# A change to a kernel

A Trainium2 kernel in Tile for eight cores. Each change is traced through the code before it is run; then its result is given, and at the end why.

## The inputs

From the reference program:

~~~python
D_MODEL = 2048
BATCH = 1
SEQ = 256
DEPTH = 1
N_MEM = 256
CONV_WIDTH = D_MODEL // 2
CONV_K = 3
HG_HEADS = 8
HG_KEY_DIM = 128
HG_VAL_DIM = D_MODEL // 2 // HG_HEADS
HG_FWIDTH = HG_HEADS * HG_KEY_DIM
HG_VWIDTH = HG_HEADS * HG_VAL_DIM
HG_CHUNK = 64
LOG_TINY = 1e-30
MEM_HEADS = 4
MEM_HEAD_DIM = D_MODEL // 2 // MEM_HEADS
MEM_WIDTH = MEM_HEADS * MEM_HEAD_DIM
BRANCH_WIDTH = D_MODEL // 2
N_BRANCH = 3
FFN_DIM = 256 * (-(-8 * D_MODEL // (3 * 256)))
RMS_EPS = 1e-6
IN_SPLITS = [CONV_WIDTH, CONV_WIDTH, CONV_WIDTH,
             HG_FWIDTH, HG_FWIDTH, HG_VWIDTH, HG_VWIDTH,
             MEM_WIDTH,
             D_MODEL, D_MODEL, D_MODEL]
N_IN = sum(IN_SPLITS)
kernel_name = 'hybrid_conv_hgrn2_memxattn_block'
_drawn_inputs = setup_float32
def setup_float32(seed: int = 0) -> dict:
    key = jax.random.key(0)
    ks = jax.random.split(key, 20)
    def nrm(k, shape, scale):
        return jax.random.normal(k, shape, jnp.float32) * scale
    def gain(k):
        return 1.0 + nrm(k, (DEPTH, D_MODEL), 0.02)
    return {
        'x': nrm(ks[0], (BATCH, SEQ, D_MODEL), 1.0),
        'mem': nrm(ks[1], (BATCH, N_MEM, D_MODEL), 1.0),
        'w_in': nrm(ks[2], (DEPTH, D_MODEL, N_IN), D_MODEL ** -0.5),
        'conv_mix_w': nrm(ks[3], (DEPTH, CONV_K, CONV_WIDTH), CONV_K ** -0.5),
        'hg_lower_bounds': nrm(ks[4], (DEPTH, HG_FWIDTH), 0.1),
        'hg_norm_w': 1.0 + nrm(ks[5], (DEPTH, HG_VWIDTH), 0.02),
        'w_mem_kv': nrm(ks[6], (DEPTH, D_MODEL, 2 * MEM_WIDTH), D_MODEL ** -0.5),
        'w_branch': nrm(ks[7], (DEPTH, N_BRANCH, BRANCH_WIDTH, D_MODEL), BRANCH_WIDTH ** -0.5),
        'w_out': nrm(ks[8], (DEPTH, D_MODEL, D_MODEL), D_MODEL ** -0.5),
        'norm_mix_pre': gain(ks[9]),
        'norm_mix_post': gain(ks[10]),
        'norm_mem': gain(ks[11]),
        'norm_ffn_pre': gain(ks[12]),
        'norm_ffn_post': gain(ks[13]),
        'w_ffn_up': nrm(ks[14], (DEPTH, D_MODEL, 2 * FFN_DIM), D_MODEL ** -0.5),
        'conv_ffn_w': nrm(ks[15], (DEPTH, CONV_K, FFN_DIM), CONV_K ** -0.5),
        'conv_ffn_b': nrm(ks[16], (DEPTH, FFN_DIM), 0.01),
        'w_ffn_down': nrm(ks[17], (DEPTH, FFN_DIM, D_MODEL), FFN_DIM ** -0.5),
    }
def setup_float32(seed=0):
    import zlib
    import numpy as np
    out = dict(_drawn_inputs(seed))
    spreads = {}
    factors = {'hg_norm_w': 27.154,
     'norm_mix_post': 3.478,
     'norm_mem': 8.0,
     'norm_ffn_pre': 3.504,
     'norm_ffn_post': 16.631,
     'conv_ffn_b': 24.296}
    for name, (base, spread) in spreads.items():
        noise = np.random.default_rng([zlib.crc32(name.encode()), seed]).standard_normal(out[name].shape)
        drawn = base * np.exp(spread * noise) if base else spread * noise
        out[name] = __import__('jax').numpy.asarray(drawn.astype(out[name].dtype))
    for name, factor in factors.items():
        out[name] = (out[name] * factor).astype(out[name].dtype)
    return out
def setup_inputs():
    return {k: jnp.asarray(v).astype(jnp.bfloat16) for k, v in setup_float32(0).items()}
~~~

## The kernel

This version passes the check below. Parts that the changes do not touch are left out, as marked.

~~~python
import numpy as np
import concourse.bass as bass
from concourse import mybir
from concourse.libnrt import CoreAddress, get_dma_mask_from_physical
F32 = mybir.dt.float32
BF = mybir.dt.bfloat16
U8 = mybir.dt.uint8
ACTF = mybir.ActivationFunctionType
ALU = mybir.AluOpType
AX = mybir.AxisListType
ALL = ("core_a", "core_b", "hbm")
GROUPS = [list(range(8))]
# ... lines 13 to 15 left out
def input_shard_spec():
    return {
        "mem": (None, ALL, None),
# ... lines 19 to 23 left out
        "conv_ffn_w": (None, None, ALL),
        "conv_ffn_b": (None, ALL),
        "w_ffn_down": (None, ALL, None),
    }
def _consts():
    import ml_dtypes
    p = np.arange(128)
    ident = np.eye(128, dtype=np.float32)
    ones = np.full((128, 128), 1.0 / 128, np.float32)
    cb = np.concatenate([ident, ones], 1).astype(ml_dtypes.bfloat16)
    blk = (p[:, None] // 8 == p[None, :] // 8).astype(np.float32) / 2048.0
    blk4 = (p[:, None] // 4 == p[None, :] // 4).astype(np.float32) / 2048.0
    blk = np.concatenate([blk4, blk], 1)
    j, i = p[:, None], p[None, :]
    masks = []
    for w in (64, 32, 16, 8, 4, 2):
        m = (j // (2 * w) == i // (2 * w)) & (j % (2 * w) < w) & (i % (2 * w) >= w)
# ... lines 41 to 48 stand in the diff
    out = outs[0]
    cb_np, blk_np, mk_np = _consts()
    d_cb = nc.inline_tensor(cb_np, name="c_idones")
    d_blk = nc.inline_tensor(blk_np, name="c_blk")
    d_mk = nc.inline_tensor(mk_np, name="c_masks")
    pid = SP.snap(SP.partition_id())
    hd = SP.snap(pid // 2)
    parity = SP.snap(pid % 2)
    w_in = ins["w_in"][0]
    w_mkv = ins["w_mem_kv"][0]
    w_up = ins["w_ffn_up"][0]
    w_br = ins["w_branch"][0]
    w_out = ins["w_out"][0]
    w_dn = ins["w_ffn_down"][0]
# ... lines 63 to 69 stand in the diff
        pp = st.enter_context(tc.psum_pool(name="pp", bufs=8))
        st.enter_context(tc.manual_schedule(engines={mybir.EngineType.PE, mybir.EngineType.Activation, mybir.EngineType.DVE}))
        def ps(shape, dt=F32):
# ... lines 73 to 93 stand in the diff
        GP.memset(stf[:], 0.0)
        GP.memset(fo[:], 1.0)
        GP.memset(sc[:], 0.0)
        GP.memset(u[:, 0:2], 0.0)
        def cvec(val, nm):
            t = cp.tile([128, 1], F32, name=nm)
            V.memset(t[:], val)
            return t
        epst, two50, ln50, mhalf = cvec(EPS, "epst"), cvec(2.0 ** -50, "two50"), cvec(-50.0 * LN2, "ln50"), cvec(-0.5, "mhalf")
        zero = cvec(0.0, "zero")
# ... lines 104 to 111 stand in the diff
                                  reason="few bulk loads in flight")
            bulk.append(i)
        def chunk(name):
            return wp.tile([128, 16, 256], BF, name=name, tag="w")
        def cols(name, src, off):
            t = chunk(name)
            r = src[:, bass.ds(off, 256)].rearrange("(k p) n -> p k n", p=128)
            for h in range(2):
# ... lines 120 to 144 stand in the diff
            t = cp.tile([128, 256], BF, name="r_" + name)
            src = ins[name][0:1, :].rearrange("o (g c) -> o g c", g=8).to_broadcast([16, 8, 256])
            SP.dma_start(out=t[:], in_=src)
            gains[name] = t
        xres = cp.tile([128, 2, 256], BF, name="xres")
        for t in range(2):
            SP.dma_start(out=xres[:, t, :],
                         in_=ins["x"][0, bass.ds(pid * 16 + 128 * t, 16), :].rearrange("t (g c) -> (t g) c", g=8))
        wBr = []
        for b in range(3):
            t = chunk("wBr%d" % b) if b != 1 else wBr[0]
            o = 8 if b == 1 else 0
            load(t[:, o:o + 8, :], w_br[b].rearrange("(k p) n -> p k n", p=128))
            wBr.append(t)
        wO = chunk("wO")
# ... lines 160 to 190 stand in the diff
        kT = cp.tile([128, 2, 256], BF, name="kT")
        qT = cp.tile([128, 2, 256], BF, name="qT")
        yr = [cp.tile([128, 8, 256], BF, name="yr%d" % b) for b in range(3)]
        mixr = [cp.tile([128, 8, 256], BF, name="mixr%d" % t) for t in range(2)]
        h2r = [cp.tile([128, 8, 16, 16], BF, name="h2r%d" % t) for t in range(2)]
        mT = xp.tile([128, 8, 16, 32], BF, name="mT", tag="x8")
        hold = tc.collective(replica_groups=GROUPS, sems=13, shared_outs=[
            t[:] for t in [mT, rF, rI, rQ, rG, rV, rCB, rCC, rCV, kT, qT] + yr + mixr + h2r])
        cc = hold.__enter__()
        def pair_send(slot, sends, arrive):
            sem = cc.sems[slot]
            for arm in tc.SwitchCoreId([mybir.EngineType.Pool], n=128):
                phys = arm.pa.phys
                for dst, src, j in sends(phys % 2):
                    to = CoreAddress.from_physical(phys - phys % 2 + j)
                    cc.remote_dma(dst, src, remote_sem=sem, pid=to.pnc, routing_id=to.rid,
                                  dma_engine_mask=get_dma_mask_from_physical(phys, phys - phys % 2 + j))
            cc.wait_inc(sem, 32, acquire=[t for t in arrive])
        def halves(e, even, odd):
            return lambda par: [((odd if par else even)[:], e[:, j, :], j) for j in range(2)]
        junk = big([128, 2048], BF, "junk")
        def trans(src, dst, gain, h, t, eng):
            pt = ps([128, 8, 128], BF)
            for k in range(8):
                kk = 8 * h + k
                PE.transpose(pt[:, k, :], src[:, t, 128 * kk:128 * (kk + 1)], ident)
            if eng is V:
                V.tensor_tensor(dst[:, 8 * h:8 * h + 8, 128 * t:128 * (t + 1)], pt[:],
                                gain[:, 8 * h:8 * h + 8].unsqueeze(2).to_broadcast([128, 8, 128]), ALU.mult)
            else:
# ... lines 221 to 232 stand in the diff
        trans(xin, hT, gx, 1, 0, V)
        ssm = cp.tile([128, 1], F32, name="ssm")
        rm = cp.tile([128, 1], F32, name="rm")
# ... lines 236 to 241 stand in the diff
        S.activation(rm[:], rm[:], ACTF.Exp, scale=-0.5)
# ... lines 243 to 258 stand in the diff
                            gm.rearrange("p (q k) -> p k q", q=4)[:, k, :].unsqueeze(1).to_broadcast([128, 32, 4]),
                            ALU.mult)
# ... lines 261 to 270 stand in the diff
        V.reciprocal(lb[:, 2:3], lb[:, 1:2])
        V.tensor_tensor(lb[:, 3:4], lb[:, 1:2], lb[:, 2:3], ALU.mult)
        V.tensor_tensor(lb[:, 4:5], lb[:, 3:4], lb[:, 3:4], ALU.subtract)
        V.tensor_scalar(lb[:, 4:5], lb[:, 4:5], 0.0, 1.0, ALU.max, ALU.min)
        V.tensor_scalar(lb[:, 5:6], lb[:, 4:5], TINY, None, ALU.add)
        V.tensor_scalar(lb[:, 6:7], lb[:, 4:5], -1.0, 1.0, ALU.mult, ALU.add)
        V.tensor_tensor(lb[:, 7:8], lb[:, 5:6], lb[:, 6:7], ALU.add)
        def proj2(w, rhs):
            p = ps([128, 2, 256])
            for c in range(2):
                for k in range(16):
                    PE.matmul(p[:, c, :], lhsT=w[:, k, 128 * c:128 * c + 128], rhs=rhs(k), start=(k == 0), stop=(k == 15))
            return p
        def xk(k):
            return hT[:, k, :]
        def scaled(p, dt):
            e = big([128, 2, 256], dt, "e") if dt == F32 else t2.tile([128, 2, 256], dt, name="e")
            V.tensor_tensor(e[:], p[:], Rx[:].unsqueeze(1).to_broadcast([128, 2, 256]), ALU.mult)
            return e
        p1 = proj2(wP1, xk)
        pr = ps([128, 256])
        PE.matmul(pr[:], lhsT=onesf[:], rhs=dg[:].rearrange("p a b -> p (a b)"), start=True, stop=True)
        Rx = cp.tile([128, 256], F32, name="Rx")
        S.copy(Rx[:], pr[:])
        e1 = scaled(p1, F32)
        pair_send(0, halves(e1, rF, rI), [rF[:], rI[:]])
        p2 = proj2(wP2, xk)
        e2 = scaled(p2, BF)
        pair_send(1, halves(e2, rQ, rG), [rQ[:], rG[:]])
        def t1(nm, shape=(128, 256), dt=F32):
            return tp.tile(list(shape), dt, name=nm)
        def silu_a(z):
            zc = t2.tile([128, 256], F32, name="zc", tag="f1", bufs=4)
            V.tensor_scalar(zc[:], z, -40.0, None, ALU.max)
            S.activation(zc[:], zc[:], ACTF.Exp, scale=-1.0)
            S.activation(zc[:], zc[:], ACTF.Ln, bias=1.0)
            S.activation(zc[:], zc[:], ACTF.Exp, scale=-1.0)
            return zc
        ef, Lf, l2, sg, kt, lf, bt = [t1(n) for n in ("ef", "Lf", "l2", "sg", "kt", "lf", "bt")]
        V.tensor_scalar(ef[:], rF[:], -75.0, None, ALU.max)
        S.activation(ef[:], ef[:], ACTF.Exp, scale=-1.0)
        S.activation(Lf[:], ef[:], ACTF.Ln, bias=two50[:], scale=2.0 ** -50)
        S.activation(l2[:], ef[:], ACTF.Ln, bias=lb[:, 7:8], scale=lb[:, 5:6])
        V.scalar_tensor_tensor(lf[:], l2[:], -50.0 * LN2, Lf[:], ALU.add, ALU.subtract)
        for c in range(2):
            s = slice(128 * c, 128 * c + 128)
            V.tensor_tensor_scan(bt[:, s], lf[:, s], zero[:].to_broadcast([128, 128]), 0.0, ALU.add, ALU.add)
        S.activation(sg[:], Lf[:], ACTF.Exp, bias=ln50[:], scale=-1.0)
        odd = lf[:].rearrange("p (n h) -> p n h", h=2)[:, :, 1]
# ... lines 320 to 329 stand in the diff
            xv = X[:, l, :].rearrange("p (n h w) -> p n h w", h=2, w=w)
            ref = bv[:, :, 0, w - 1:w].to_broadcast([128, nb, w])
            V.tensor_tensor(xv[:, :, 0, :], ref, bv[:, :, 0, :], ALU.subtract)
            V.tensor_tensor(xv[:, :, 1, :], bv[:, :, 1, :], ref, ALU.subtract)
        def pair_gram(l, w):
            def vw(t):
                return t.rearrange("p (n h w) -> p n h w", h=2, w=w)
            xv, gv = vw(X[:, l, :]), vw(G[:, l, :])
# ... lines 338 to 344 stand in the diff
            decay(l, LW[l])
        V.tensor_scalar(X[:, 6, 0:128], bt[:, 0:128], -1.0, bt[:, 127:128], ALU.mult, ALU.add)
        V.tensor_copy(X[:, 6, 128:256], bt[:, 128:256])
        S.activation(X[:, 4:7, :], X[:, 4:7, :], ACTF.Exp)
# ... lines 349 to 377 stand in the diff
            p = ps([128, 2, 128], BF)
            for t in range(2):
                PE.transpose(p[:, t, :], src[:, 128 * t:128 * t + 128], ident)
            S.copy(dst[:], p[:])
        tok_major(rIb, vt)
        sct = t1("sct", (128, 128), BF)
        for l0 in range(0, 8, 2):
            pg = ps([128, 2, 2, 128])
            for l in (l0, l0 + 1):
                if l == 7:
                    PE.matmul(pg[:, 1, 0, :], lhsT=G[:, 6, 0:128], rhs=G[:, 6, 128:256], start=True, stop=True)
                    continue
                for c in range(2):
                    s = slice(128 * c, 128 * c + 128)
                    if l < 6:
                        PE.matmul(pg[:, l - l0, c, :], lhsT=G[:, l, s], rhs=G[:, l, s], start=True, stop=True)
                    else:
                        PE.matmul(pg[:, 0, c, :], lhsT=qb[:, 1, s], rhs=qb[:, 0, s], start=True, stop=True)
            for l in (l0, l0 + 1):
# ... lines 397 to 403 stand in the diff
            sl = slice(128 * tok, 128 * tok + 128)
            p = ps([128, 128])
            for k in range(16):
                PE.matmul(p[:], lhsT=wG[b][:, k, 128 * c:128 * c + 128], rhs=hT[:, k, sl], start=(k == 0), stop=(k == 15))
            V.tensor_tensor(zg[:, b, c, :], p[:], Rx[:, sl], ALU.mult)
        zg0 = tp.tile([128, 3, 2, 128], F32, name="zg")
        gate(zg0, 0, 0, 0)
        pscs = []
        for t in range(2):
            psc = ps([128, 256])
            for c in range(2):
                PE.matmul(psc[:], lhsT=qT[:, c, 128 * t:128 * t + 128], rhs=kT[:, c, :], start=(c == 0), stop=(c == 1))
            pscs.append(psc)
        gate(zg0, 0, 1, 0)
        pes = []
        for t in range(2):
            mx = t2.tile([128, 1], F32, name="mx")
            V.reduce_max(mx[:], pscs[t][:], axis=AX.X)
            V.tensor_scalar(mx[:], mx[:], -1.0 / 16, None, ALU.mult)
            pe_ = t2.tile([128, 256], F32, name="pe_", tag="f1", bufs=4)
            sm = t2.tile([128, 1], F32, name="sm")
            S.activation(pe_[:], pscs[t][:], ACTF.Exp, bias=mx[:], scale=1.0 / 16, accum_out=sm[:])
            pes.append((pe_, sm))
        po = ps([128, 256])
        PE.matmul(po[:, 0:128], lhsT=vt[:, 0, :], rhs=sc[:, 0, :], start=True, stop=True)
        PE.matmul(po[:, 128:256], lhsT=vt[:, 0, :], rhs=sct[:], start=True, stop=False)
        PE.matmul(po[:, 128:256], lhsT=vt[:, 1, :], rhs=sc[:, 1, :], start=False, stop=True)
        osq = t1("osq", dt=BF)
        S.activation(osq[:], po[:], ACTF.Square)
# ... lines 433 to 443 stand in the diff
            V.reciprocal(sm[:], sm[:])
            pb = t2.tile([128, 256], BF, name="pb", tag="hb", bufs=3)
            V.tensor_scalar(pb[:], pe_[:], sm[:], None, ALU.mult)
            pbs.append(pb)
        V.tensor_tensor(ro[:], ro[:], sgg[:], ALU.mult)
        yb = t1("yb", dt=BF)
        V.scalar_tensor_tensor(yb[:], po[:], par[:, 36:37], ro[:], ALU.mult, ALU.mult)
        def gather_y(b, src):
# ... lines 452 to 468 stand in the diff
                PE.transpose(ptp[:, m, 128 * t:128 * t + 128], pbs[t][:, 128 * m:128 * m + 128], ident)
        S.copy(pT[:], ptp[:])
        gate(zg0, 2, 0, 0)
        pym = ps([128, 256])
        for m in range(2):
            PE.matmul(pym[:], lhsT=mv[:, m, :], rhs=pT[:, m, :], start=(m == 0), stop=(m == 1))
        ym = t1("ym", dt=BF)
# ... lines 476 to 484 stand in the diff
                sizes=dict(S=8, t=16, g=8, c=256))
            cc.wait_inc(cc.sems[slot], n, acquire=[rr])
        def sum_parts(rr):
            pm = ps([128, 256])
            for r in range(8):
                PE.matmul(pm[:], lhsT=ident, rhs=rr[:, r, :], start=(r == 0), stop=(r == 7))
            return pm
        def rstd_a(v):
            sq = t2.tile([128, 256], BF, name="sqj", tag="hb", bufs=3)
            ss = t2.tile([128, 1], F32, name="ssq")
            S.activation(sq[:], v, ACTF.Square, accum_out=ss[:])
            return ss
        def rstd_b(ss):
            pr = ps([128, 1])
            PE.matmul(pr[:], lhsT=blk[:, 1, :], rhs=ss[:], start=True, stop=True)
            r = t2.tile([128, 1], F32, name="rsd")
# ... lines 501 to 507 stand in the diff
            for b in (1, 0, 2):
                for k in range(8):
                    w = wBr[b][:, (8 if b == 1 else 0) + k, 128 * c:128 * c + 128]
                    PE.matmul(pb_[:, b, :], lhsT=w, rhs=yr[b][:, k, ts], start=(k == 0), stop=(k == 7))
            pr = t2.tile([128, 3, 128], F32, name="mpr")
            V.scalar_tensor_tensor(pr[:], gt[t][:, :, c, :], 1.0, pb_[:], ALU.add, ALU.mult)
            V.tensor_tensor(pr[:, 0, :], pr[:, 0, :], pr[:, 1, :], ALU.add)
            V.tensor_tensor(mg[:, c, :], pr[:, 0, :], pr[:, 2, :], ALU.add)
        def mix_out(mg):
            part = big([128, 2048], BF, "part")
            pos = []
            for n in range(4):
                po_ = ps([128, 512])
                PE.matmul(po_[:], lhsT=mg[:, 0, :], rhs=wOv[:, 0, 512 * n:512 * n + 512], start=True, stop=False)
                pos.append(po_)
            for n in range(4):
                PE.matmul(pos[n][:], lhsT=mg[:, 1, :], rhs=wOv[:, 1, 512 * n:512 * n + 512], start=False, stop=True)
                if n % 2 == 0:
                    S.mul(part[:, 512 * n:512 * n + 512], pos[n][:], 0.5)
                else:
                    V.tensor_scalar(part[:, 512 * n:512 * n + 512], pos[n][:], 0.5, None, ALU.mult)
            return part
        def chain1(t, part):
# ... lines 531 to 536 left out
            m = t2.tile([128, 256], F32, name="rsm", tag="f1", bufs=4)
            V.scalar_tensor_tensor(m[:], pm[:], r[:], gains["norm_mix_post"][:], ALU.mult, ALU.mult)
            V.tensor_tensor(x1[:, t, :], m[:], xres[:, t, :], ALU.add)
            ss2 = rstd_a(x1[:, t, :])
            yield
            r2 = rstd_b(ss2)
            h2 = t2.tile([128, 256], BF, name="h2", tag="hb", bufs=3)
            V.scalar_tensor_tensor(h2[:], x1[:, t, :], r2[:], gains["norm_ffn_pre"][:], ALU.mult, ALU.mult)
            yield
            pt = ps([128, 2, 128], BF)
            for c in range(2):
                PE.transpose(pt[:, c, :], h2[:, 128 * c:128 * c + 128], ident)
            hs = t2.tile([128, 8, 2, 16], BF, name="hs")
            V.tensor_copy(hs[:, :, 0, :], pt[:, 0, :].rearrange("p (t g) -> p g t", g=8))
            S.copy(hs[:, :, 1, :], pt[:, 1, :].rearrange("p (t g) -> p g t", g=8))
            n = cc.remote_dma_broadcast_einops(
                h2r[t][:].rearrange("p r k t -> p r (k t)"), hs[:].rearrange("p g c t -> p (g c t)"),
                remote_sem=cc.sems[10 + t], repeat="R p f -> S p R f")
            cc.wait_inc(cc.sems[10 + t], n, acquire=[h2r[t][:]])
            yield
        mg0 = t2.tile([128, 2, 128], BF, name="mg")
        merge_c(0, 0, mg0)
        merge_c(0, 1, mg0)
        psf = ps([128, 64], BF)
        PE.transpose(psf[:], stf[:], ident[0:64, 0:64])
        fpar = cp.tile([128, 64], F32, name="fpar")
# ... lines 563 to 623 stand in the diff
            send_parts(part, ffnr[:, t, :, :], t)
            yield
            pm = sum_parts(ffnr[:, t, :, :])
            ss = rstd_a(pm[:])
            yield
            r = rstd_b(ss)
            m = t2.tile([128, 256], F32, name="rsm", tag="f1", bufs=4)
            V.scalar_tensor_tensor(m[:], pm[:], r[:], gains["norm_ffn_post"][:], ALU.mult, ALU.mult)
            fo_ = t2.tile([128, 256], BF, name="fin", tag="hb", bufs=3)
            V.tensor_tensor(fo_[:], m[:], x1[:, t, :], ALU.add)
            n = cc.remote_dma_broadcast_einops(fr[:, t, :, :], fo_[:], remote_sem=cc.sems[2 + t], repeat="R p f -> S p R f")
            cc.wait_inc(cc.sems[2 + t], n, acquire=[fr[:, t, :, :]])
            SP.dma_start(out=out[0, 128 * t:128 * t + 128, :].rearrange("(R t) (g c) -> (t g) R c", R=8, g=8),
                         in_=fr[:, t, :, :])
            yield
        up_half(0, lambda i: next(ch1) if i in (3, 5, 7, 9) else None)
        hold.__exit__(None, None, None)
        hold = tc.collective(replica_groups=GROUPS, sems=4, shared_outs=[ffnr[:], fr[:]])
        cc = hold.__enter__()
        c20 = chain2(0, down_half(0))
        next(c20)
        up_half(1, lambda i: next(c20) if i in (3, 5) else None)
        c21 = chain2(1, down_half(1))
        for _ in range(3):
            next(c21)
        hold.__exit__(None, None, None)
~~~

## The check

Each version is built for the chip and then run in the instruction-level simulator with its race detector on. The run must end, and the outputs must be finite and agree with the reference within bounds. A version can fail by a data race, a semaphore race, a deadlock, NaN or inf, wrong values, a read of memory that it has not written, or a refusal by the build. The simulator fills memory that was never written with NaN and refuses most reads of bytes that still belong to an earlier tile. Tile gives a tile its slot at its first write; tiles of one tag take their slots in the order in which the code first writes them, while other ready work may be reordered; a deadlock over slots is found when the kernel is built. The race detector takes semaphore waits and drains, with what follows from them, as order. Queue order serves between TensorE's matmuls and transposes, except in the row-tile case below; on another engine it does not order a compute instruction's write after an earlier compute instruction's read, whatever the distance. It also counts as data races, when nothing orders them, two engines on one PSUM bank and 32-partition quadrant, reads included; two matmuls from different row tiles of one tiling mode into one bank and quadrant; and two Pool instructions in which different Q7 cores both read or both write the same 16 partitions, the cores being counted from each operand's start partition. A wait on an engine's compute instruction covers its earlier compute instructions. Most reads of SBUF or PSUM bytes last written under another tensor's name are refused, padding included.

## Change 1, to the kernel above

~~~diff
--- before.py
+++ after.py
@@ -41,8 +41,7 @@
         masks.append(m)
     masks.append((j // 2 == i // 2) & (j <= i))
     mk = np.stack(masks, 1).astype(np.uint8)
-    mk = np.repeat(mk[:, :, None, :], 2, axis=2)
-    return cb, blk.astype(np.float32), np.ascontiguousarray(mk.reshape(128, 7 * 256))
+    return cb, blk.astype(np.float32), np.ascontiguousarray(mk.reshape(128, 7 * 128))
 def kernel(tc, ins, outs):
     nc = tc.nc
     V, S, PE, GP, SP = nc.vector, nc.scalar, nc.tensor, nc.gpsimd, nc.sync
@@ -63,7 +62,7 @@
     import contextlib
     with contextlib.ExitStack() as st:
         cp = st.enter_context(tc.sbuf_pool(name="cp", bufs=1))
-        wp = st.enter_context(tc.sbuf_pool(name="wp", bufs=7))
+        wp = st.enter_context(tc.sbuf_pool(name="wp", bufs=9))
         xp = st.enter_context(tc.sbuf_pool(name="xp", bufs=2))
         tp = st.enter_context(tc.sbuf_pool(name="tp", bufs=1))
         t2 = st.enter_context(tc.sbuf_pool(name="t2", bufs=2))
@@ -73,21 +72,28 @@
             return pp.tile(shape, dt, name="ps", tag="ps")
         def big(shape, dt, nm):
             return tp.tile(shape, dt, name=nm, tag="rr", bufs=3)
-        stgA = cp.tile([32, 128], BF, name="stgA")
-        S.dma_start(out=stgA[0:16, :], in_=ins["norm_mix_pre"][0].rearrange("(k p) -> k p", p=128))
+        warm = cp.tile([128, 512], BF, name="warm")
+        V.memset(warm[:], 0.0)
+        def keep_warm(n, w=512):
+            p = ps([128, 512])
+            for _ in range(n):
+                PE.matmul(p[:, 0:w], lhsT=warm[:, 0:128], rhs=warm[:, 0:w], start=True, stop=True)
+        keep_warm(8)
         idones = cp.tile([128, 256], BF, name="idones")
         S.dma_start(out=idones[:], in_=d_cb[:, :])
         ident, ones = idones[:, 0:128], idones[:, 128:256]
+        stgA = cp.tile([16, 128], BF, name="stgA")
+        S.dma_start(out=stgA[:], in_=ins["norm_mix_pre"][0].rearrange("(k p) -> k p", p=128))
         S.preload_act_table_set("natural_log_exp_and_others")
-        S.dma_start(out=stgA[16:32, :], in_=ins["norm_mem"][0].rearrange("(k p) -> k p", p=128))
         blk = cp.tile([128, 2, 128], F32, name="blk")
-        masks = cp.tile([128, 7, 2, 128], U8, name="masks")
+        masks = cp.tile([128, 7, 128], U8, name="masks")
         stg = cp.tile([64, 128], BF, name="stg")
         stf = cp.tile([64, 128], BF, name="stf")
-        fo = tp.tile([128, 2, 256], F32, name="fo")
+        fo = tp.tile([128, 2, 256], F32, name="fo", tag="fo")
         sc = tp.tile([128, 2, 128], BF, name="sc")
         u = tp.tile([128, 258], F32, name="u")
         GP.memset(stg[:], 0.0)
+        GP.dma_start(out=stg[16:32, :], in_=ins["norm_mem"][0].rearrange("(k p) -> k p", p=128))
         GP.dma_start(out=stg[35:36, :], in_=ins["hg_lower_bounds"][:, :])
         GP.dma_start(out=stg[32:35, :], in_=ins["conv_mix_w"][0])
         GP.dma_start(out=stg[36:37, :], in_=ins["hg_norm_w"][:, :])
@@ -104,8 +110,12 @@
         onesf = cp.tile([128, 128], F32, name="onesf")
         V.memset(onesf[:], 1.0)
         bulk = []
-        def load(dst, src):
+        def load(dst, src, after=None):
             i = SP.dma_start(out=dst, in_=src)
+            if after is not None:
+                tc.add_manual_dep(i.ins, after.ins.name,
+                                  mybir.DependencyInfo(mybir.DependencyClass.Sync, mybir.DependencyReason.DATA),
+                                  reason="behind an exchange")
             if len(bulk) >= 3:
                 tc.add_manual_dep(i.ins, bulk[-3].ins.name,
                                   mybir.DependencyInfo(mybir.DependencyClass.Sync, mybir.DependencyReason.DATA),
@@ -120,25 +130,28 @@
                 load(t[:, 8 * h:8 * h + 8, :], r[:, 8 * h:8 * h + 8, :])
             return t
         xin = xp.tile([128, 2, 2048], BF, name="xin", tag="x8")
-        load(xin[:, 0, :], ins["x"][0, 0:128, :])
-        memo = cp.tile([128, 512], BF, name="memo")
-        SP.dma_start(out=memo[:], in_=ins["mem"][0].rearrange("t (q c) -> (t q) c", q=4))
-        load(xin[:, 1, :], ins["x"][0, 128:256, :])
+        memo = tp.tile([128, 512], BF, name="memo", tag="m1")
+        for t in range(2):
+            for h in range(2):
+                load(xin[:, t, 1024 * h:1024 * h + 1024], ins["x"][0, 128 * t:128 * t + 128, 1024 * h:1024 * h + 1024])
+            if t == 0:
+                SP.dma_start(out=memo[:], in_=ins["mem"][0].rearrange("t (q c) -> (t q) c", q=4))
         SP.dma_start(out=blk[:].rearrange("p a b -> p (a b)"), in_=d_blk[:, :])
         wP1 = cols("wP1", w_in, hd * 256 + parity * 1024 + 4096)
         wP2 = cols("wP2", w_in, hd * 256 + parity * 3072 + 3072)
+        wP5 = cols("wP5", w_in, hd * 256 + parity * 1024 + 1024)
         wP3 = cols("wP3", w_mkv, hd * 256 + parity * 1024)
         wP4 = cols("wP4", w_in, (1 - parity) * 7168 + hd * 256)
-        wP5 = cols("wP5", w_in, hd * 256 + parity * 1024 + 1024)
-        SP.dma_start(out=masks[:].rearrange("p a b c -> p (a b c)"), in_=d_mk[:, :])
+        SP.dma_start(out=masks[:].rearrange("p a c -> p (a c)"), in_=d_mk[:, :])
         wG = [cols("wG0", w_in, pid * 256 + 8192)]
-        for i in range(3):
-            SP.dma_start(out=stf[5 * i:5 * i + 5, :],
-                         in_=ins["conv_ffn_w"][0][i, 0:640].rearrange("(k p) -> k p", p=128))
+        cw, cbias = ins["conv_ffn_w"][0], ins["conv_ffn_b"]
+        for i, c0 in enumerate((0, 128, 256, 448, 576)):
+            SP.dma_start(out=stf[3 * i:3 * i + 3, :], in_=cw[:, c0:c0 + 128])
+        SP.dma_start(out=stf[15:18, 0:64], in_=cw[:, 384:448])
         wG.append(cols("wG1", w_in, pid * 256 + 8192 + 2048))
-        SP.dma_start(out=stf[15:18, 0:64], in_=ins["conv_ffn_w"][0][:, 640:704])
-        SP.dma_start(out=stf[18:23, :], in_=ins["conv_ffn_b"][0, 0:640].rearrange("(k p) -> k p", p=128))
-        SP.dma_start(out=stf[23:24, 0:64], in_=ins["conv_ffn_b"][0:1, 640:704])
+        SP.dma_start(out=stf[18:21, :], in_=cbias[0, 0:384].rearrange("(k p) -> k p", p=128))
+        SP.dma_start(out=stf[21:23, :], in_=cbias[0, 448:704].rearrange("(k p) -> k p", p=128))
+        SP.dma_start(out=stf[23:24, 0:64], in_=cbias[0:1, 384:448])
         wG.append(cols("wG2", w_in, pid * 256 + 8192 + 4096))
         gains = {}
         for name in ("norm_mix_post", "norm_ffn_pre", "norm_ffn_post"):
@@ -160,31 +173,6 @@
         wOv = wO[:].rearrange("p a b -> p (a b)").rearrange("p (k n) -> p k n", k=2)
         for k in range(2):
             load(wOv[:, k, :], w_out[128 * k:128 * (k + 1), :])
-        upr = w_up.rearrange("(k p) n -> p k n", p=128)
-        def up_load(dst, c0, n):
-            for h in range(2):
-                load(dst[:, 8 * h:8 * h + 8, :], upr[:, 8 * h:8 * h + 8, bass.ds(pid * 704 + c0, n)])
-        wU0, wU1, wU2, wU3 = [chunk("wU%d" % i) for i in range(4)]
-        wU4 = cp.tile([128, 16, 384], BF, name="wU4")
-        up_load(wU2[:, :, 0:192], 512, 192)
-        load(wU2[:, :, 192:256], upr[:, :, bass.ds(pid * 704 + 5632 + 640, 64)])
-        up_load(wU0, 0, 256)
-        up_load(wU3, 5632, 256)
-        up_load(wU1, 256, 256)
-        up_load(wU4, 5632 + 256, 384)
-        wUt = []
-        for t_ in (wU0, wU1, wU2, wU3):
-            wUt += [t_[:, :, 0:128], t_[:, :, 128:256]]
-        wUt += [wU4[:, :, 128 * i:128 * i + 128] for i in range(3)]
-        wD = []
-        for c in range(3):
-            t = chunk("wD%d" % c)
-            tv = t[:].rearrange("p a b -> p (a b)").rearrange("p (k n) -> p k n", k=2)
-            for k in range(2):
-                r0 = 256 * c + 128 * k
-                n = min(128, 704 - r0)
-                load(tv[0:n, k, :], w_dn[r0:r0 + n, :])
-                wD.append(tv[:, k, :])
         rF = cp.tile([128, 256], F32, name="rF")
         rI = cp.tile([128, 256], F32, name="rI")
         rQ, rG, rV, rCB, rCC, rCV = [cp.tile([128, 256], BF, name="r" + n) for n in ("Q", "G", "V", "CB", "CC", "CV")]
@@ -221,12 +209,11 @@
                 for k in range(8):
                     kk = 8 * h + k
                     S.activation(dst[:, kk, 128 * t:128 * (t + 1)], pt[:, k, :], ACTF.Copy, scale=gain[:, kk:kk + 1])
-        pstA = ps([128, 32], BF)
-        PE.transpose(pstA[:], stgA[:], ident[0:32, 0:32])
-        gx = cp.tile([128, 32], F32, name="gx")
+        pstA = ps([128, 16], BF)
+        PE.transpose(pstA[:], stgA[:], ident[0:16, 0:16])
+        gx = cp.tile([128, 16], F32, name="gx")
         V.tensor_copy(gx[:], pstA[:])
-        gm = gx[:, 16:32]
-        hT = cp.tile([128, 16, 256], BF, name="hT")
+        hT = tp.tile([128, 16, 256], BF, name="hT", tag="hT")
         ssx = cp.tile([128, 2], F32, name="ssx")
         S.activation(junk[:], xin[:, 0, :], ACTF.Square, accum_out=ssx[:, 0:1])
         trans(xin, hT, gx, 0, 0, V)
@@ -236,6 +223,7 @@
         S.activation(junk[:, 0:512], memo[:], ACTF.Square, accum_out=ssm[:])
         S.activation(junk[:], xin[:, 1, :], ACTF.Square, accum_out=ssx[:, 1:2])
         trans(xin, hT, gx, 0, 1, V)
+        trans(xin, hT, gx, 1, 1, V)
         prm = ps([128, 1])
         PE.matmul(prm[:], lhsT=blk[:, 0, :], rhs=ssm[:], start=True, stop=True)
         S.activation(rm[:], prm[:], ACTF.Ln, bias=epst[:])
@@ -243,16 +231,17 @@
         rt = cp.tile([128, 2], F32, name="rt")
         S.activation(rt[:], ssx[:], ACTF.Ln, bias=epst[:], scale=1.0 / 2048)
         S.activation(rt[:], rt[:], ACTF.Exp, scale=-0.5)
-        trans(xin, hT, gx, 1, 1, S)
-        mnb = cp.tile([128, 512], BF, name="mnb")
+        mnb = tp.tile([128, 512], BF, name="mnb", tag="m2")
         V.tensor_scalar(mnb[:], memo[:], rm[:], None, ALU.mult)
-        dg = tp.tile([128, 2, 128], F32, name="dg")
-        for t in range(2):
-            V.tensor_scalar(dg[:, t, :], ident, rt[:, t:t + 1], None, ALU.mult)
+        pst = ps([128, 64], BF)
+        PE.transpose(pst[:], stg[:], ident[0:64, 0:64])
+        par = cp.tile([128, 64], F32, name="par")
+        V.tensor_copy(par[:], pst[:])
+        gm = par[:, 16:32]
         pmt = ps([128, 4, 128], BF)
         for k in range(4):
             PE.transpose(pmt[:, k, :], mnb[:, 128 * k:128 * k + 128], ident)
-        ms = cp.tile([128, 16, 32], BF, name="ms")
+        ms = tp.tile([128, 16, 32], BF, name="ms", tag="m3")
         for k in range(4):
             V.tensor_tensor(ms[:].rearrange("p (q k) t -> p k t q", q=4)[:, k, :, :],
                             pmt[:].rearrange("p k (t q) -> p k t q", q=4)[:, k, :, :],
@@ -261,10 +250,9 @@
         n_ = cc.remote_dma_broadcast_einops(mT[:].rearrange("p r k t -> p r (k t)"), ms[:].rearrange("p k t -> p (k t)"),
                                             remote_sem=cc.sems[12], repeat="R p f -> S p R f")
         cc.wait_inc(cc.sems[12], n_, acquire=[mT[:]])
-        pst = ps([128, 64], BF)
-        PE.transpose(pst[:], stg[:], ident[0:64, 0:64])
-        par = cp.tile([128, 64], F32, name="par")
-        V.tensor_copy(par[:], pst[:])
+        dg = tp.tile([128, 2, 128], F32, name="dg")
+        for t in range(2):
+            V.tensor_scalar(dg[:, t, :], ident, rt[:, t:t + 1], None, ALU.mult)
         lb = cp.tile([128, 8], F32, name="lb")
         V.tensor_tensor(lb[:, 0:1], par[:, 35:36], par[:, 35:36], ALU.subtract)
         S.activation(lb[:, 1:2], lb[:, 0:1], ACTF.Exp)
@@ -320,10 +308,10 @@
         fov = fo[:].rearrange("p a (n h) -> p a n h", h=2)
         S.activation(fov[:, 0, :, 1], odd, ACTF.Exp)
         S.activation(fov[:, 1, :, 1], odd, ACTF.Exp, scale=-1.0)
-        p3 = proj2(wP3, lambda k: mT[:, :, k, :])
+        p5 = proj2(wP5, xk)
         zq = silu_a(rQ[:])
         X = tp.tile([128, 7, 256], F32, name="X", tag="X")
-        G = t1("G", (128, 7, 256), BF)
+        G = tp.tile([128, 7, 256], BF, name="G", tag="G")
         def decay(l, w):
             nb = 128 // w
             bv = bt[:].rearrange("p (n h w) -> p n h w", h=2, w=w)
@@ -338,7 +326,11 @@
             V.tensor_tensor(gv[:, :, 0, :], xv[:, :, 0, :], vw(kt[:])[:, :, 0, :], ALU.mult)
             V.tensor_tensor(gv[:, :, 1, :], xv[:, :, 1, :], vw(qt[:])[:, :, 1, :], ALU.mult)
         LW = (64, 32, 16, 8, 4, 2)
-        for l in range(4):
+        decay(0, 64)
+        decay(1, 32)
+        e5 = scaled(p5, BF)
+        pair_send(4, halves(e5, rCC, rCV), [rCC[:], rCV[:]])
+        for l in (2, 3):
             decay(l, LW[l])
         S.activation(X[:, 0:4, :], X[:, 0:4, :], ACTF.Exp)
         for l in range(4, 6):
@@ -349,29 +341,32 @@
         V.scalar_tensor_tensor(kt[:], ef[:], lb[:, 6:7], sg[:], ALU.mult, ALU.mult)
         qt = t1("qt")
         V.scalar_tensor_tensor(qt[:], rQ[:], 128.0 ** -0.5, zq[:], ALU.mult, ALU.mult)
+        p3 = proj2(wP3, lambda k: mT[:, :, k, :])
         e3 = t2.tile([128, 2, 256], BF, name="e")
         S.copy(e3[:], p3[:])
         pair_send(2, lambda p: [(rV[:], e3[:, j, :], j) if p else
                                 (kT[:].rearrange("p a b -> p (a b)"), e3[:].rearrange("p a b -> p (a b)"), j)
                                 for j in range(2)], [kT[:], rV[:]])
-        for l in range(4):
-            pair_gram(l, LW[l])
+        GP.tensor_tensor(u[:, 2:258], rCV[:], rCC[:], ALU.mult)
+        cv = t1("cv")
+        cu = t1("cu")
+        for i in range(3):
+            GP.tensor_tensor((cu if i else cv)[:], u[:, i:i + 256], par[:, 32 + i:33 + i].to_broadcast([128, 256]), ALU.mult)
+            if i:
+                GP.tensor_tensor(cv[:], cv[:], cu[:], ALU.add)
+        for l in range(7):
+            pair_gram(l, LW[l] if l < 6 else 128)
         p4 = proj2(wP4, xk)
+        rIb = t1("rIb", dt=BF)
+        S.copy(rIb[:], rI[:])
+        qb = t1("qb", (128, 2, 256), BF)
+        V.tensor_tensor(qb[:, 0, :], qt[:], fo[:, 0, :], ALU.mult)
+        V.tensor_tensor(qb[:, 1, :], kt[:], fo[:, 1, :], ALU.mult)
+        zs = silu_a(rG[:])
         e4 = scaled(p4, BF)
         pair_send(3, lambda p: [(rCB[:], e4[:, j, :], j) if p else
                                 (qT[:].rearrange("p a b -> p (a b)"), e4[:].rearrange("p a b -> p (a b)"), j)
                                 for j in range(2)], [qT[:], rCB[:]])
-        for l in range(4, 7):
-            pair_gram(l, LW[l] if l < 6 else 128)
-        qb = t1("qb", (128, 2, 256), BF)
-        V.tensor_tensor(qb[:, 0, :], qt[:], fo[:, 0, :], ALU.mult)
-        V.tensor_tensor(qb[:, 1, :], kt[:], fo[:, 1, :], ALU.mult)
-        rIb = t1("rIb", dt=BF)
-        S.copy(rIb[:], rI[:])
-        zs = silu_a(rG[:])
-        p5 = proj2(wP5, xk)
-        e5 = scaled(p5, BF)
-        pair_send(4, halves(e5, rCC, rCV), [rCC[:], rCV[:]])
         vt = t1("vt", (128, 2, 128), BF)
         mv = t1("mv", (128, 2, 128), BF)
         def tok_major(src, dst):
@@ -397,7 +392,7 @@
                 if l == 7:
                     S.copy(sct[:], pg[:, 1, 0, :])
                 else:
-                    V.copy_predicated(sc[:], masks[:, l, :, :], pg[:, l - l0, :, :])
+                    V.copy_predicated(sc[:], masks[:, l, :].unsqueeze(1).to_broadcast([128, 2, 128]), pg[:, l - l0, :, :])
         tok_major(rV, mv)
         gt = [cp.tile([128, 3, 2, 128], BF, name="gt%d" % t) for t in range(2)]
         def gate(zg, b, c, tok):
@@ -433,11 +428,11 @@
         gate(zg0, 1, 0, 0)
         pn = ps([128, 256])
         PE.matmul(pn[:], lhsT=ones, rhs=osq[:], start=True, stop=True)
-        ro = t1("ro")
+        ro = tp.tile([128, 256], F32, name="ro", tag="m1")
         S.activation(ro[:], pn[:], ACTF.Ln, bias=epst[:])
         S.activation(ro[:], ro[:], ACTF.Exp, scale=-0.5)
         S.preload_act_table_set("gelu_apprx_tanh_and_others")
-        sgg = t1("sgg")
+        sgg = tp.tile([128, 256], F32, name="sgg", tag="m2")
         V.scalar_tensor_tensor(sgg[:], rG[:], 1.0, zs[:], ALU.mult, ALU.mult)
         pbs = []
         for pe_, sm in pes:
@@ -452,17 +447,12 @@
             sem = cc.sems[5 + b]
             n = cc.remote_dma_broadcast_einops(yr[b][:], src[:], remote_sem=sem, repeat="R p f -> S p R f")
             cc.wait_inc(sem, n, acquire=[yr[b][:]])
-        V.tensor_tensor(u[:, 2:258], rCV[:], rCC[:], ALU.mult)
-        cv = t1("cv")
-        V.tensor_scalar(cv[:], u[:, 0:256], par[:, 32:33], None, ALU.mult)
-        V.scalar_tensor_tensor(cv[:], u[:, 1:257], par[:, 33:34], cv[:], ALU.mult, ALU.add)
-        V.scalar_tensor_tensor(cv[:], u[:, 2:258], par[:, 34:35], cv[:], ALU.mult, ALU.add)
         ya = t1("ya", dt=BF)
-        V.tensor_tensor(ya[:], rCB[:], cv[:], ALU.mult)
+        GP.tensor_tensor(ya[:], rCB[:], cv[:], ALU.mult)
+        gather_y(0, ya)
         gather_y(1, yb)
-        gather_y(0, ya)
         gate(zg0, 1, 1, 0)
-        pT = t1("pT", (128, 2, 256), BF)
+        pT = tp.tile([128, 2, 256], BF, name="pT", tag="m3")
         ptp = ps([128, 2, 256], BF)
         for t in range(2):
             for m in range(2):
@@ -476,9 +466,41 @@
         S.copy(ym[:], pym[:])
         gather_y(2, ym)
         gate(zg0, 2, 1, 0)
+        zg1 = tp.tile([128, 3, 2, 128], F32, name="zg1")
+        gate(zg1, 0, 0, 1)
+        gate(zg1, 0, 1, 1)
         S.activation(gt[0][:], zg0[:], ACTF.Tanh, scale=0.5)
         gb = tp.tile([128, 6, 258], F32, name="gb", tag="X")
         GP.memset(gb[:, :, 0:2], 0.0)
+        upr = w_up.rearrange("(k p) n -> p k n", p=128)
+        wUx = [wp.tile([128, 4, 768], BF, name="wUx%d" % q, tag="w") for q in range(4)]
+        wUg = chunk("wUg")
+        wUv = [wp.tile([128, 8, 384], BF, name="wUv%d" % q, tag="w") for q in range(2)]
+        def up_load(dst, k0, nk, c0, n, after=None):
+            load(dst, upr[:, k0:k0 + nk, bass.ds(pid * 704 + c0, n)], after)
+        def up_x(q, after=None):
+            up_load(wUx[q][:, :, 0:448], 4 * q, 4, 0, 448, after)
+            up_load(wUx[q][:, :, 448:768], 4 * q, 4, 5632 + 384, 320, after)
+        def up_g(after=None):
+            for h in range(2):
+                up_load(wUg[:, 8 * h:8 * h + 8, :], 8 * h, 8, 448, 256, after)
+        def up_v(after=None):
+            for h in range(2):
+                up_load(wUv[h][:], 8 * h, 8, 5632, 384, after)
+        FT = [(384, 64, 15, 23), (448, 128, 9, 21), (576, 128, 12, 22), (0, 128, 0, 18), (128, 128, 3, 19), (256, 128, 6, 20)]
+        def up_w(c0, value, k):
+            if value:
+                return wUv[k // 8][:, k % 8, c0:c0 + 128] if c0 < 384 else wUx[k // 4][:, k % 4, c0 + 64:c0 + 192]
+            return wUx[k // 4][:, k % 4, c0:c0 + 128] if c0 < 448 else wUg[:, k, c0 - 448:c0 - 320]
+        wD = []
+        def down_load(c, after=None):
+            t = chunk("wD%d" % c) if c < 2 else tp.tile([128, 16, 256], BF, name="wD2", tag="hT")
+            tv = t[:].rearrange("p a b -> p (a b)").rearrange("p (k n) -> p k n", k=2)
+            for k in range(2):
+                r0, n = FT[2 * c + k][:2]
+                load(tv[0:n, k, :], w_dn[r0:r0 + n, :], after)
+                wD.append(tv[:, k, :])
+        up_x(0)
         def send_parts(part, rr, slot):
             n = cc.remote_dma_broadcast_einops(
                 rr, part[:], remote_sem=cc.sems[slot], rearrange="R (S t) (g c) -> S (t g) R c",
@@ -501,7 +523,7 @@
             V.tensor_scalar(r[:], pr[:], EPS, None, ALU.add)
             GP.tensor_tensor(r[:], r[:], mhalf[:], ALU.pow)
             return r
-        x1 = cp.tile([128, 2, 256], F32, name="x1")
+        x1 = tp.tile([128, 2, 256], F32, name="x1", tag="fo")
         def merge_c(t, c, mg):
             ts = slice(128 * t, 128 * t + 128)
             pb_ = ps([128, 3, 128])
@@ -563,61 +585,65 @@
         ch = chain1(0, mix_out(mg0))
         next(ch)
         V.tensor_copy(fpar[:], psf[:])
-        zg1 = tp.tile([128, 3, 2, 128], F32, name="zg")
-        for b in range(3):
+        for q in (1, 2, 3):
+            up_x(q, cc.last_trigger)
+        for b in (1, 2):
             for c in range(2):
                 gate(zg1, b, c, 1)
-                if (b, c) != (0, 0) and (b, c) != (0, 1):
+                if (b, c) != (1, 0):
                     next(ch)
         S.activation(gt[1][:], zg1[:], ACTF.Tanh, scale=0.5)
         mg1 = t2.tile([128, 2, 128], BF, name="mg")
         merge_c(1, 0, mg1)
         merge_c(1, 1, mg1)
+        next(ch)
+        up_g(cc.last_trigger)
+        up_v()
         ch1 = chain1(1, mix_out(mg1))
         next(ch1)
+        for c in range(3):
+            down_load(c, cc.last_trigger)
         ffnr = xp.tile([128, 2, 8, 256], BF, name="ffnr", tag="x8")
         fr = xp.tile([128, 2, 8, 256], BF, name="fr", tag="x8")
-        act = cp.tile([128, 2, 6, 128], BF, name="act")
-        def tap(n, i, c):
-            j = 15 + i if c == 5 else 5 * i + c
-            return fpar[0:n, j:j + 1]
-        def up_tile(t, c):
+        act = tp.tile([128, 2, 6, 128], BF, name="act", tag="G")
+        def up_tile(t, c0, value):
             p = ps([128, 128])
             for k in range(16):
-                PE.matmul(p[:].rearrange("p (r t) -> p r t", r=8), lhsT=wUt[c][:, k, :],
+                PE.matmul(p[:].rearrange("p (r t) -> p r t", r=8), lhsT=up_w(c0, value, k),
                           rhs=h2r[t][:, :, k, :], start=(k == 0), stop=(k == 15))
             return p
         def up_half(t, between):
             b0 = 128 * t
-            for i_, c in enumerate((5, 0, 1, 2, 3, 4)):
-                n = 64 if c == 5 else 128
-                p = up_tile(t, c)
+            for c, (c0, n, tap0, bias) in enumerate(FT):
+                p = up_tile(t, c0, False)
                 S.copy(gb[0:n, c, 2 + b0:130 + b0], p[0:n, :])
                 cv_ = t2.tile([128, 128], F32, name="cvf", tag="f1", bufs=4)
-                S.activation(cv_[0:n, :], p[0:n, :], ACTF.Identity, bias=fpar[0:n, 18 + c:19 + c], scale=tap(n, 2, c))
+                def tap(i):
+                    return fpar[0:n, tap0 + i:tap0 + i + 1]
+                S.activation(cv_[0:n, :], p[0:n, :], ACTF.Identity, bias=fpar[0:n, bias:bias + 1], scale=tap(2))
                 for i in (1, 0):
-                    V.scalar_tensor_tensor(cv_[0:n, :], gb[0:n, c, b0 + i:b0 + i + 128], tap(n, i, c), cv_[0:n, :],
+                    V.scalar_tensor_tensor(cv_[0:n, :], gb[0:n, c, b0 + i:b0 + i + 128], tap(i), cv_[0:n, :],
                                            ALU.mult, ALU.add)
                 ge = t2.tile([128, 128], F32, name="ge", tag="f1", bufs=4)
                 S.activation(ge[0:n, :], cv_[0:n, :], ACTF.Gelu_apprx_tanh)
-                between(2 * i_)
-                if c == 5:
-                    V.tensor_tensor(act[0:64, t, 5, :], p[64:128, :], ge[0:64, :], ALU.mult)
+                between(2 * c)
+                if n == 64:
+                    V.tensor_tensor(act[0:64, t, c, :], p[64:128, :], ge[0:64, :], ALU.mult)
                 else:
-                    pv = up_tile(t, 6 + c)
+                    pv = up_tile(t, c0, True)
                     V.tensor_tensor(act[:, t, c, :], pv[:], ge[:], ALU.mult)
-                    between(2 * i_ + 1)
+                    between(2 * c + 1)
         def down_half(t):
             part = big([128, 2048], BF, "part")
             pds = [ps([128, 512]) for _ in range(4)]
-            for i, c in enumerate((5, 0, 1, 2, 3, 4)):
-                q = 64 if c == 5 else 128
+            for c in range(6):
+                q = FT[c][1]
                 for n in range(4):
                     PE.matmul(pds[n][:], lhsT=act[0:q, t, c, :], rhs=wD[c][0:q, 512 * n:512 * n + 512],
-                              start=(i == 0), stop=(i == 5))
-                    if i == 5 and n % 2 == 0:
+                              start=(c == 0), stop=(c == 5))
+                    if c == 5 and n % 2 == 0:
                         S.copy(part[:, 512 * n:512 * n + 512], pds[n][:])
-                    elif i == 5:
+                    elif c == 5:
                         V.tensor_copy(part[:, 512 * n:512 * n + 512], pds[n][:])
             return part
         def chain2(t, part):
~~~

### Trace

1. Inventory in diff order.
 - `_consts`: masks become 7*128 wide. `wp` goes from 7 to 9 slots.
 - `warm`/`keep_warm` take one `ps` bank. `stgA` shrinks to 16 rows, and `norm_mem` moves into `stg[16:32]`. `masks` is [128,7,128]; `fo` gets a tag.
 - `load` gains `after`. `xin` is loaded in four pieces. `memo`, `mnb`, `ms` move to tags m1, m2, m3. `wP5` is loaded earlier. `stf` rows are laid out anew.
 - The `wU*`/`wD` loads move late, with new layouts. `hT` moves to `tp`. `trans(1,1)` is on V. `par` comes earlier, `gm` and `dg` later.
 - p5 and send 4 precede p3/send 2 and p4/send 3. The convolution moves to Pool.
 - `ro`, `sgg`, `pT`, `x1`, `act`, `wD2` reuse tags m1, m2, m3, fo, G, hT. `zg1` gets its own slot.
 - The `ch` steps, `FT`, `up_w`, `up_half` and `down_half` are renumbered.

2. Masks. `np.stack(masks, 1)` holds six plus one masks, so it is [128,7,128], and the reshape to 896 fits. The DMA view "p a c" is 896 bytes. `copy_predicated` reads the mask as [128,2,128] with a zero step; the old array held the same copy twice, so the values agree. A zero-step source in SBUF starting at partition 0 is an ordinary access pattern.

3. `keep_warm`. `warm` is memset before PE reads it. Eight matmuls with `start=True` rewrite one bank; TensorE queue order covers them and no other engine reads the bank. Its slot returns after the eighth.

4. Gains. Is `gm` written before use? `GP.memset(stg[:], 0.0)` precedes the DMA into rows 16..31, and Tile tracks that write-after-write. The transpose puts row 16+k into `par[:, 16+k]`, so `gm = par[:, 16:32]` equals the old `gx[:, 16:32]`. `par` is copied before `ms` uses it. `gx` is now 16 columns, and `trans` indexes kk 0..15. The 16-row transpose uses `ident[0:16, 0:16]`, matching shapes. `dg` reads `rt` and stands before the `pr` matmul that uses it.

5. Convolution on Pool. Could Pool meet PSUM? Operands `u`, `rCV`, `rCC`, `par`, `cv`, `cu`, `rCB`, `ya` are all SBUF. The `u` product follows send 4, whose `wait_inc` acquires `rCC`, `rCV`. i=0 writes `cv`; i=1 and i=2 write `cu` and add. That is the three taps at offsets 0, 1, 2 with columns 32, 33, 34, as before. Every operand starts at partition 0 over 128, so each Q7 core keeps its own partitions; the Trainium skill's GPSIMD page says consecutive Pool instructions are no barrier between cores, but no core reads another's share here. Same-Pool dependencies through `cv` get Tile's waits.

6. Exchanges. Each slot 0..4 is still used once, and every core issues 0, 1, 4, 2, 3 alike. Can the shift deadlock? p5 needs only `hT` and `wP5`; p3 needs `mT`, whose send precedes. The two-deep `e` tag goes e2, e5, e3, e4: e3 waits on e2's send and e4 on e5's, both issued earlier. On "f1", zq, zs and the two `pe_` fill four slots in the same order as before.

7. Slots of tag "w". First writes: wP1, wP2, wP5, wP3, wP4, wG0, wG1, wG2, wBr0 fill nine. Then wBr2 takes wP1's, wO wP2's, wUx0 wP5's, wUx1 wP3's, wUx2 wP4's, wUx3 wG0's, wUg wG1's, wUv0 wG2's, wUv1 wBr0's, wD0 wBr2's, wD1 wO's.
 Does wUx3's load wait on something behind it? wG0's last reads are `gate(zg1, 0, 0, 1)` and `gate(zg1, 0, 1, 1)`, now before `up_x`. wG1 and wG2 end in the loop before `up_g`; wBr0 and wBr2 end with `merge_c(1, 1, mg1)`; wO ends in the `mix_out(mg1)` that precedes `down_load`. `up_x(1..3)` wait on the trigger of the first `ch` step (its send stands in left-out lines), `up_g` on the fifth, `down_load` on that of `ch1`. All of those rest on loads already queued, so no cycle forms.

8. Other tags. fo's last reads are the `qb` products, before `x1`. G's are the gram matmuls, before `act`. hT's is `gate(zg1, 2, 1, 1)`, before `wD2`. memo and mnb end before `ro` and `sgg`. `ms` is a remote-send source: is its slot given away early? Tile's release depends on all accessors, the send included, as for the recycled `e`.

9. Space. Added: 16384 (`wp`) + 1024 (`warm`) + 3072 (`zg1`) + 1024 (`cu`) = 21504 B. Removed: `wU4` 12288, `masks` 896. Step 1's doubled mask was 7*256 = 1792 bytes, so the saving is 896. Also `gx` 64, m1 to m3 3072, fo 2048, act 3072: 21440 B. The net is +64 B plus any padding, small growth. The full total is not formed here.

10. FFN layout. `up_x` puts gate 0..447 in columns 0..447 and value 384..703 in 448..767. The 384 tile reads 384:512: gate 384..447, then value 384..447, so `p[64:128]` is right. Value 448 reads 512:640, i.e. 384+64 = 448; value 576 reads 640:768. Gates 448 and 576 read `wUg` 0:128 and 128:256; values below 384 read `wUv`. All columns are written.
 Taps: 0 to rows 0..2, 128 to 3, 256 to 6, 448 to 9, 576 to 12, 384 to 15. Biases: 18, 19, 20, then 448 to 21, 576 to 22, 384 to 23. `FT` agrees on every row. `wD[2c+k]` follows `FT[2c+k]`, and the 64-row tile is read as `act[0:64]`, `wD[0][0:64]`.

11. Generators. `ch`: one step, then (1,1), (2,0), (2,1), then one more: five, as before. `between` receives 0, 2, 3, 4, 5 up to 11, the earlier sequence, so `ch1` and `c20` advance equally. `fpar` is copied before `up_half`.

12. Weighing. No value, slot or exchange fault was found. The riskiest new accesses are the late weight loads into recycled slots behind `cc.last_trigger`; they are closed by the gates and `mix_out` being issued ahead of the loads that take over their slots. The residual risk is the tight space and that attribute's unseen definition. The forecast is that the version will pass.

Verdict before the run: it passes the check (chance of passing: 80 in 100).

### Result

The version passed the check.

## Why change 1 passed

A near version read memory that it had not written, or went out of bounds:

~~~text
concourse.bass_interp.WorkerFailure: Worker process crashed during simulation: 1 (exit code 1), 2 (exit code 1), 3 (exit code 1), 4 (exit code 1), 5 (exit code 1), 6 (exit code 1), 7 (exit code 1), 8 (exit code 1)
Worker 1 raised ValueError: stf_135: access pattern [[384, 3], [1, 384]] at element offset 0, with 2-byte elements, spans bytes [0, 768) of each partition, counted from the tensor's first byte there, but the tensor's bytes there are [0, 256). On trn2 a run past the end does not wrap into the next partition: it lands on whatever is allocated after the tensor in the same one. Keep the access inside the tensor, or allocate one tensor that covers the whole range
[cut]
~~~

From that version to this one:

~~~diff
--- before.py
+++ after.py
@@ -146,6 +146,6 @@
         wG = [cols("wG0", w_in, pid * 256 + 8192)]
         cw, cbias = ins["conv_ffn_w"][0], ins["conv_ffn_b"]
-        SP.dma_start(out=stf[0:9, :].rearrange("(i k) p -> i k p", i=3), in_=cw[:, 0:384].rearrange("i (k p) -> i k p", k=3))
-        SP.dma_start(out=stf[9:15, :].rearrange("(i k) p -> i k p", i=3), in_=cw[:, 448:704].rearrange("i (k p) -> i k p", k=2))
+        for i, c0 in enumerate((0, 128, 256, 448, 576)):
+            SP.dma_start(out=stf[3 * i:3 * i + 3, :], in_=cw[:, c0:c0 + 128])
         SP.dma_start(out=stf[15:18, 0:64], in_=cw[:, 384:448])
         wG.append(cols("wG1", w_in, pid * 256 + 8192 + 2048))
@@ -488,6 +488,5 @@
             for h in range(2):
                 up_load(wUv[h][:], 8 * h, 8, 5632, 384, after)
-        FT = [(384, 64, 15, 1, 23), (448, 128, 9, 2, 21), (576, 128, 10, 2, 22),
-              (0, 128, 0, 3, 18), (128, 128, 1, 3, 19), (256, 128, 2, 3, 20)]
+        FT = [(384, 64, 15, 23), (448, 128, 9, 21), (576, 128, 12, 22), (0, 128, 0, 18), (128, 128, 3, 19), (256, 128, 6, 20)]
         def up_w(c0, value, k):
             if value:
@@ -616,10 +615,10 @@
         def up_half(t, between):
             b0 = 128 * t
-            for c, (c0, n, tap0, step, bias) in enumerate(FT):
+            for c, (c0, n, tap0, bias) in enumerate(FT):
                 p = up_tile(t, c0, False)
                 S.copy(gb[0:n, c, 2 + b0:130 + b0], p[0:n, :])
                 cv_ = t2.tile([128, 128], F32, name="cvf", tag="f1", bufs=4)
                 def tap(i):
-                    return fpar[0:n, tap0 + step * i:tap0 + step * i + 1]
+                    return fpar[0:n, tap0 + i:tap0 + i + 1]
                 S.activation(cv_[0:n, :], p[0:n, :], ACTF.Identity, bias=fpar[0:n, bias:bias + 1], scale=tap(2))
                 for i in (1, 0):
~~~

The place that could most easily have broken is the filling of `stf` with the FFN taps. The near version viewed the destination as `stf[0:9, :].rearrange("(i k) p -> i k p", i=3)`, so a dim after the first stepped whole partitions. Its message prints the lowered pattern `[[384, 3], [1, 384]]`. The leading dim steps 3 rows of 128, and the `k` rows have merged into one run of 384 two-byte elements. That run spans 768 bytes in a partition where `stf` has 256. The message states that a run past the row's end does not wrap into the next partition; the Trainium skill's page on DMA states that too, and adds that partitions come from dim 0 alone.

This version writes `stf[3 * i:3 * i + 3, :]` from `cw[:, c0:c0 + 128]`, five times: three consecutive partitions, one full row of 256 bytes each, with nothing after dim 0 leaving the row. The rows are therefore grouped by channel block, and the readers follow: `FT` gives tap bases 0, 3, 6, 9, 12 and 15, and `fpar[0:n, tap0 + i:tap0 + i + 1]` steps by one for every tile, where the near version stepped by 3 or 2 for all but the 64-channel tile.

The two bias loads that split `(k p)` do so on the DRAM side, and their `stf` slices step one row.

The trace in hindsight. The forecast was right. The pass was reached by steps 5 to 8 and 10, but of the `stf` loads step 10 checks only which row each tap and bias lands in. It does not test whether the new `stf` destinations keep to dim 0, which is the place where the near version failed; step 12 names the late weight loads as the riskiest access instead.

The byte sums of step 9 recount to 21504 and 21440, net 64.

The result settles the tight space, the `cc.last_trigger` attribute and, in the simulator, the reuse of the slot of `ms`. Step 7 rested partly on left-out lines, and step 8's release after the send was an assumption about Tile. Behaviour on a chip: not run.

To carry over. When a change packs several rows into one SBUF tile by DMA, check that each SBUF-side pattern reaches its partitions through dim 0 only and that each run fits the tile's row in bytes; then check that every reader's row index follows the new layout.
